# A change to a kernel

A Trainium2 kernel in raw Bass. Each change is traced through the code before it is run; then its result is given, and at the end why.

## The inputs

From the reference program:

~~~python
D_MODEL = 2048
BATCH = 1
SEQ = 256
DEPTH = 2
N_META = 16
N_A = DEPTH // 2
N_B = DEPTH - N_A
HG_KDIM = 128
HG_HEADS = D_MODEL // HG_KDIM
HG_FDIM = HG_HEADS * HG_KDIM
HG_VDIM = D_MODEL // HG_HEADS
CHUNK = 64
FOX_HEADS = 16
FOX_HDIM = D_MODEL // FOX_HEADS
Q_BLOCK = 128
EPS = 1e-6
MASK_VALUE = -1e30
DEPTH_2 = 1
HYENA_WIDTH = 1024
HYENA_ORDER = 2
HYENA_EMB = 33
HYENA_FILTER_HIDDEN = 64
HYENA_FAST_DECAY = 0.3
HYENA_SLOW_DECAY = 1.5
HYENA_TARGET = 1e-2
MLSTM_WIDTH = 1024
MLSTM_HEADS = 4
MLSTM_HEAD_DIM = MLSTM_WIDTH // MLSTM_HEADS
MLSTM_CHUNK = 128
N_MLSTM_GATES = 4 * MLSTM_HEADS
SHORT_CONV = 3
SHORT_CONV_CH = 3 * HYENA_WIDTH + 2 * MLSTM_WIDTH
IN_COLS = SHORT_CONV_CH + 2 * MLSTM_WIDTH + N_MLSTM_GATES + 2 * D_MODEL
FFN_HIDDEN = -(-8 * D_MODEL // (3 * 256)) * 256
RMS_EPS = 1e-6
_drawn_inputs = setup_inputs
def setup_inputs(seed=0):
    out = dict(first_inputs(seed))
    for name, value in second_inputs(seed + 1).items():
        if name != "x":
            out[name + "_2"] = value
    return out
def setup_inputs(seed=0):
    import zlib
    import numpy as np
    out = dict(_drawn_inputs(seed))
    spreads = {}
    factors = {'gamma_lb': 6.844,
     'a_norm': 3.129,
     'a_out_norm': 4.174,
     'kv_norm': 8.0,
     'fox_b_f': 4.451,
     'fox_k_norm': 8.0,
     'b_norm': 8.0,
     'b_q_norm': 8.0,
     'filt_freq1_2': 30.072,
     'filt_freq2_2': 30.968,
     'norm1_w_2': 8.0,
     'w_in_2': 3.483,
     'conv_w_2': 3.466,
     'conv_b_2': 64.0,
     'filt_w1_2': 3.624,
     'filt_b1_2': 4.386,
     'filt_w2_2': 3.616,
     'filt_b2_2': 8.0,
     'filt_w3_2': 3.584,
     'hyena_bias_2': 5.976,
     'mlstm_gate_bias_2': 64.0,
     'w_branch_a_2': 3.52,
     'w_branch_b_2': 64.0,
     'w_out_2': 3.473,
     'norm2_w_2': 64.0,
     'w_gate_up_2': 33.992,
     'w_down_2': 34.008}
    for name, (base, spread) in spreads.items():
        noise = np.random.default_rng([zlib.crc32(name.encode()), seed]).standard_normal(out[name].shape)
        drawn = base * np.exp(spread * noise) if base else spread * noise
        out[name] = jnp.asarray(drawn.astype(out[name].dtype))
    for name, factor in factors.items():
        out[name] = (out[name] * factor).astype(out[name].dtype)
    return out
~~~

## The kernel

This version passes the check below. Parts that the changes do not touch are left out, as marked.

~~~python
from contextlib import ExitStack
import numpy as np
import concourse.bass as bass
from concourse import mybir
F32 = mybir.dt.float32
F32R = mybir.dt.float32r
U32 = mybir.dt.uint32
ALU = mybir.AluOpType
ACT = mybir.ActivationFunctionType
X = mybir.AxisListType.X
P = 128
D = 2048
NT = D // P
META, SEQ = 16, 256
T = META + SEQ
HEADS = 16
# ... lines 17 to 30 left out
COLS = {}
# ... lines 32 to 36 left out
    COLS[_name] = _n
    _n += _w
NPARAM = _n
# ... lines 40 to 44 left out
class Product:
    chunks = 0
# ... lines 47 to 102 left out
        before = self.prologue + sum(a + b for a, b in self.fills[:i])
# ... lines 104 to 111 left out
    Product.chunks, Product.uses = 0, [0, 0]
# ... lines 113 to 129 left out
def program(nc, stream, h_in, params, consts, masks_a, mask_fox, mask_ml, dft, windows, z_pos, w1, w2, w3, gain_f, f_rows, out):
# ... lines 131 to 140 left out
    with ExitStack() as ctx:
        sems = {}
        def S(name):
            if name not in sems:
                sems[name] = ctx.enter_context(nc.semaphore(name))
            return sems[name]
        def sb(stack, name, shape, dt=F32):
            return stack.enter_context(nc.sbuf_tensor(name, shape, dt))
# ... lines 149 to 152 left out
        par = sb(ctx, "par", [P, NPARAM])
# ... lines 154 to 159 left out
        ident = cst[:, 0:128]
        ones = cst[:, 143:144]
        all_ones = ones.to_broadcast([P, P])
        PS = ctx.enter_context(nc.psum_tensor("PS", [P, 8, 512], F32))
# ... lines 164 to 193 left out
        with ExitStack() as ph:
            f_y = sb(ph, "f_y", [P, 2, D])
            f_gain = sb(ph, "f_gain", [P, D])
# ... lines 197 to 199 left out
        x_hi_flat = sb(ctx, "XH", [P, NT * T + 4 * STEP], F32R)
        x_lo_flat = sb(ctx, "XL", [P, NT * T + 4 * STEP], F32R)
        with ExitStack() as ph:
            AQ = sb(ph, "AQ", [P, NT, T])
# ... lines 204 to 216 stand in the diff
            BK = sb(ph, "BK", [P, NT, T])
            BV = sb(ph, "BV", [P, NT, T])
            BQ = sb(ph, "BQ", [P, NT, SEQ])
            BZ = sb(ph, "BZ", [P, NT, SEQ])
# ... lines 221 to 224 left out
            b_gq = sb(ph, "b_gq", [P, NT])
# ... lines 226 to 239 left out
        with ExitStack() as ph:
# ... lines 241 to 243 left out
            with ExitStack() as sub:
                MV = sb(sub, "MV", [P, HT, SEQ])
                QK = sb(sub, "QK", [P, 2 * HT, SEQ])
                ml_m = sb(sub, "ml_m", [P, 2, 2, SEQ])
                dftm = sb(sub, "dftm", [P, 4, 2, P])
# ... lines 249 to 283 left out
        def x_piece(flat, q, n):
            if n == T:
                return flat[:, WIDE + 4 * q * T:WIDE + 4 * (q + 1) * T].rearrange("p (k t) -> p k t", t=T)
            return flat[:, bass.ds(q * (4 * SEQ) + (KICK + STEP), 4 * SEQ)].rearrange("p (k t) -> p k t", t=SEQ)
        def x_parts(flat, q, n):
            whole = x_piece(flat, q, n)
# ... lines 290 to 295 stand in the diff
            return AZ[:, :, :] if g == 0 else AV[:, 4 * g - 4:4 * g, :]
        block = ctx.enter_context(nc.Block())
# ... lines 298 to 318 left out
        def follow(eng, q, chunk, before, parts, mid=lambda: None, at=2, early={}, late={}, ready=0, nth=2):
# ... lines 320 to 344 left out
        def _(sp):
# ... lines 346 to 350 left out
            sp.dma_start(par[:, 0:NT], params[:, 0:NT]).then_inc(S("params_landed"), 16)
# ... lines 352 to 362 left out
            sp.dma_start(par[:, NT:NPARAM], params[:, NT:NPARAM]).then_inc(S("params_landed"), 16)
# ... lines 364 to 369 left out
            for n, (tb, part) in enumerate(((0, 0), (0, 1), (1, 0), (1, 1))):
# ... lines 371 to 374 left out
                cols = slice(1024 * part, 1024 * part + 1024)
                sp.dma_start(out[tb, :, cols], f_y[:, tb, cols]).then_inc(S("stored"), 16)
            sp.wait_ge(S("stored"), 64)
# ... lines 378 to 389 stand in the diff
            gp.dma_start(f_w[:, 1, :], w2).then_inc(S("mlp_landed"), 16)
            gp.wait_ge(S("f_sum"), 2)
            for a, b in ((0, 144), (144, 416)):
                gp.dma_start(f_rows[:, a:b], F_row[:, 1, 0:b - a]).then_inc(S("f_stored"), 16)
            gp.wait_ge(S("f_stored"), 32)
            for h in range(HEADS):
                if h >= 2:
                    gp.wait_ge(S("b_logit"), 2 * (h - 1))
                gp.dma_start(b_G[h % 2][:, :], mask_fox).then_inc(S(f"b_bias{h % 2}"), 16)
                gp.wait_ge(S(f"b_bias{h % 2}"), 32 * (h // 2) + 16)
# ... lines 400 to 411 stand in the diff
                for part in range(2):
                    gp.wait_ge(S("y_k"), 2 * u + part + 1)
                    even, odd = y_EO[:, part, 0, :], y_EO[:, part, 1, :]
                    gp.tensor_tensor(y_K[:, part, 0, :], even, odd, ALU.add).then_inc(S("y_bins"), 1)
                    gp.tensor_tensor(y_K[:, part, 1, :], even, odd, ALU.subtract).then_inc(S("y_bins"), 1)
            filter_bins(0)
            gp.wait_ge(S("y_filt"), 4 * 2)
            gp.dma_start(w3_t[:, :, :], w3[1]).then_inc(S("w3_landed"), 16)
            gp.wait_ge(S("y_windowed"), 2 * 2)
            gp.dma_start(y_win[:, :, :], windows[:, :, 512:1024]).then_inc(S("window_landed"), 16)
# ... lines 422 to 428 stand in the diff
            def hi_part(flat, q, n, src):
                for dst, tiles in x_parts(flat, q, n):
                    ins = act.activation(dst, src[:, tiles, :], ACT.Copy)
                return ins
            def own(ins, name=None, count=None):
                if name is None:
                    n_self[0] += 1
                name, count = name or "act_own", count or n_self[0]
                ins.then_inc(S(name), 1)
                act.wait_ge(S(name), count)
            def chunk(q, p, gg, c):
# ... lines 440 to 442 left out
                act.activation(halves(hi, s, q.tokens, q.shift), raw_halves(s), ACT.Copy).then_inc(hi_ready, 1)
            def prep(k):
                act.wait_ge(landed[k % RING], 16 * (k // RING + 1))
                act.wait_ge(chunk_used, k + 1)
                act.activation(halves(hi, k % RING, tokens_of(k)), raw_halves(k % RING), ACT.Copy).then_inc(hi_ready, 1)
# ... lines 448 to 458 left out
            def squares(q, scratch, tok0, n):
                act.activation(scratch[:, 4 * q:4 * q + 4, 0:n], H[:, 4 * q:4 * q + 4, tok0:tok0 + n],
                               ACT.Square).then_inc(S("squares"), 1)
# ... lines 462 to 482 left out
            def filter_sine(layer):
                act.wait_ge(S("f_arg"), layer + 1)
                own(act.activation(h2_sum[0:FILT, :] if layer else f_t[:, 1, :], f_t[:, 0, :], ACT.Sin), "f_sin", layer + 1)
                if layer:
                    back = slice(FILT, 2 * FILT)
                    act.activation(h2_dif[0:FILT, :], h2_sum[0:FILT, :], ACT.Copy).then_inc(S("h2_ready"), 1)
                    act.activation(h2_sum[back, 1:SEQ], h2_sum[0:FILT, 1:SEQ], ACT.Copy).then_inc(S("h2_ready"), 1)
                    act.activation(h2_dif[back, 1:SEQ], h2_sum[0:FILT, 1:SEQ], ACT.Copy, scale=-1.0).then_inc(S("h2_ready"), 1)
            def a_piece(k):
                def do():
                    act.wait_ge(S("xg_ready"), 4 * k + 4)
                    act.activation(x_piece(x_hi_flat, k, T), AB[:, 4 * k:4 * k + 4, :], ACT.Copy).then_inc(S("xh_ready"), 1)
# ... lines 495 to 497 left out
            def a_opening():
                act.wait_ge(S("w_first"), 16)
                act.wait_ge(chunk_used, 1)
                act.activation(halves(hi, 0, T)[:, 0, :], raw_halves(0)[:, 0, :], ACT.Copy).then_inc(S("first_act"), 1)
                act.wait_ge(S("xg_ready"), 2)
                act.activation(x_piece(x_hi_flat, 0, T)[:, 0:2, :], AB[:, 0:2, :], ACT.Copy).then_inc(S("first_act"), 1)
                act.wait_ge(landed[0], 16)
                act.activation(halves(hi, 0, T)[:, 1, :], raw_halves(0)[:, 1, :], ACT.Copy).then_inc(hi_ready, 1)
                act.wait_ge(S("xg_ready"), 4)
                act.activation(x_piece(x_hi_flat, 0, T)[:, 2:4, :], AB[:, 2:4, :], ACT.Copy).then_inc(S("xh_ready"), 1)
# ... lines 508 to 511 left out
            def a_first_sums():
# ... lines 513 to 515 left out
                act.activation(gam[:, 3:5, :], gam[:, 1:3, :], ACT.Exp).then_inc(S("gam_exp"), 1)
# ... lines 517 to 523 left out
            def with_log(p, gg):
                quarter = 2 * (p - 4) + gg
                act.wait_ge(S("a_forget"), 4 * quarter + 4)
                act.activation(AB[:, 4 * quarter:4 * quarter + 4, :], AF[:, 4 * quarter:4 * quarter + 4, :],
                               ACT.Ln).then_inc(S("a_log"), 1)
            tail = follow(act, q, chunk, lambda: None,
# ... lines 530 to 545 stand in the diff
            def a_silu(g):
                act.wait_ge(S("a_zout"), 4 * g + 4)
                act.activation(a_gates(g), a_gates(g), ACT.Silu).then_inc(S("a_gate"), 1)
            def a_inverse(g):
# ... lines 550 to 552 left out
                act.activation(v, v, ACT.Exp, scale=-0.5).then_inc(S("a_inv"), 1)
# ... lines 554 to 562 left out
            act.wait_ge(S("a_summed"), HEADS)
            own(act.activation(dec[:, :, :], AB[:, :, 15::64], ACT.Exp), "a_decay", 1)
            act.wait_ge(S("a_cleared"), 1)
# ... lines 566 to 571 stand in the diff
            for i in range(HEADS):
                s = i % 2
                if 0 < i < HEADS - 1:
                    a_exps(i + 1)
# ... lines 576 to 585 stand in the diff
                if i >= 2:
                    a_out_copy(i - 2)
# ... lines 588 to 629 left out
            def b_log(n):
# ... lines 631 to 636 left out
                act.activation(b_roots(n // 8, w)[:, n % 8, :], PS[:, b_bank[n], 0:w], ACT.Ln, bias=eps_t[:, :],
                               scale=1.0 / P).then_inc(S("b_log"), 1)
# ... lines 639 to 876 left out
        def _(dve):
            n_self = [0]
            def own(ins, name=None, count=None):
                if name is None:
                    n_self[0] += 1
                name, count = name or "dve_own", count or n_self[0]
                ins.then_inc(S(name), 1)
                dve.wait_ge(S(name), count)
            def own_last(ins):
                n_self[0] += 1
                ins.then_inc(S("dve_own"), 1)
# ... lines 888 to 929 left out
            def input_pieces(name, i, gain, scratch, tok0, n, tail):
                pieces = [input_piece(name, scratch, n, k) for k in range(4)]
                def last():
# ... lines 933 to 1019 left out
            def a_first_sums():
# ... lines 1021 to 1023 left out
                dve.tensor_tensor(gam[:, 1, :], g0, gam[:, 0, :], ALU.subtract).then_inc(S("gam_diff"), 1)
                dve.tensor_tensor(gam[:, 2, :], g1, gam[:, 0, :], ALU.subtract).then_inc(S("gam_diff"), 1)
                dve.wait_ge(S("gam_exp"), 1)
                own(dve.tensor_tensor(gam[:, 0, :], gam[:, 3, :], gam[:, 4, :], ALU.add))
                own(dve.reciprocal(gam[:, 0, :], gam[:, 0, :]))
# ... lines 1029 to 1038 stand in the diff
                if (p, gg) == (0, 0):
                    a_first_sums()
                    a_clear()
                scaled(q, AQ, 0)(p, gg)
            def forget(p, gg):
                quarter = 2 * (p - 4) + gg
# ... lines 1045 to 1117 stand in the diff
                    .then_inc(S("a_zout"), 1)
            def a_finish(g):
# ... lines 1120 to 1130 left out
            for k in range(RING):
                if k == RING - 1:
# ... lines 1133 to 1144 stand in the diff
                if 0 < i < HEADS - 1:
                    a_diffs(i + 1)
                if i:
# ... lines 1148 to 1158 stand in the diff
                if i >= 1:
                    a_states(i - 1)
# ... lines 1161 to 1184 left out
            def b_input():
# ... lines 1186 to 1193 left out
                own(dve.tensor_tensor(F_row[:, 0, :], PS[0:HEADS, 0, 0:T], small[0:HEADS, 1, :], ALU.mult))
                dve.sem_inc(bank_free[0], 1)
# ... lines 1196 to 1203 stand in the diff
                own(dve.scalar_tensor_tensor(out=F_row[:, 4, :], in0=F_row[:, 0, :], scalar=0.0, in1=F_row[:, 3, :],
                                             op0=ALU.min, op1=ALU.subtract))
                own(dve.tensor_tensor_scan(F_row[:, 5, :], ones[0:HEADS, 0:1].to_broadcast([HEADS, T]), F_row[:, 4, :], 0.0,
# ... lines 1207 to 1228 left out
            def b_logits(h):
# ... lines 1230 to 1234 left out
                for i, (a, b) in enumerate(((0, 144), (144, 416))):
                    dve.scalar_tensor_tensor(out=b_L[s][:, a:b], in0=PS[:, 4, a:b],
                                             scalar=b_FQ[:, HEADS * i + h:HEADS * i + h + 1],
                                             in1=b_G[s][:, a:b], op0=ALU.add, op1=ALU.add).then_inc(S("b_logit"), 1)
# ... lines 1239 to 1321 left out
            def conv(dst_tiles, tile0):
                rest = MG[:, 2 * NT - GROUP:2 * NT, :]
                def after(p, gg):
# ... lines 1325 to 1333 left out
                    def col(name, j, k=0):
# ... lines 1335 to 1381 left out
            def mlstm(fill):
                def arguments(n):
# ... lines 1384 to 1387 left out
                    dve.tensor_tensor(m_NM[s][:, :, :], PS[:, 2, 0:SEQ].unsqueeze(1).to_broadcast([P, 2, SEQ]),
                                      ml_m[:, d, :, :], ALU.add).then_inc(S("m_arg"), 1)
# ... lines 1390 to 1409 left out
                def both_ways(h):
                    dve.wait_ge(S("m_fw"), 2 * h + 2)
                    if h:
                        dve.wait_ge(S("m_yt"), h)
                    for tb in range(2):
# ... lines 1415 to 1421 stand in the diff
                    if n == 0:
                        dve.memset(m_VT[:, :, :, 2 * P:2 * P + 1], 1.0).then_inc(S("m_ones"), 1)
# ... lines 1424 to 1439 left out
            def hyena():
                def windowed(u):
                    if u % 2 == 0:
                        dve.wait_ge(S("window_landed"), 16 * (u // 2 + 1))
                    for way, t in enumerate((y_SUM[:, :, :], y_FB[:, 0, :, :])):
# ... lines 1445 to 1447 left out
                        bank = filter_bank[u][way]
                        dve.tensor_tensor(t, PS[:, bank:bank + 2, :], y_win[:, :, :], ALU.mult).then_inc(S("y_windowed"), 1)
# ... lines 1450 to 1461 left out
                def spectra_product(u, part, between=lambda: None):
                    dve.wait_ge(S("y_bins"), 4 * u + 4)
                    cols = slice(SEQ * part, SEQ * part + SEQ)
# ... lines 1465 to 1479 left out
                def gated(u, part):
                    half, o = u // 2, u % 2
# ... lines 1482 to 1589 left out
            def final_last(tb):
                return dve.scalar_tensor_tensor(out=f_y[:, tb, 1536:D], in0=PS[:, 6 + tb, :], scalar=f_rs[:, 2, tb:tb + 1],
                                                in1=f_gain[:, 1536:D], op0=ALU.mult, op1=ALU.mult)
            def final_gain(p, gg):
                g = 2 * p + gg
# ... lines 1595 to 1601 stand in the diff
                    return
                dve.wait_ge(S("f_gained"), 3)
# ... lines 1604 to 1612 left out
        def _(pe):
# ... lines 1614 to 1617 left out
            def product(q, xh=x_hi_flat, xl=x_lo_flat, between={}, pieces=None, opening=False):
                def pair(p, first):
                    for gg in range(2):
                        pe.wait_ge(bank_free[gg], p + (q.use0[gg] + 1))
                        for c in range(q.k_chunks):
# ... lines 1623 to 1628 left out
                            for kk in range(2):
# ... lines 1630 to 1638 left out
                                for j in range(GROUP):
                                    col = slice(128 * j, 128 * j + 128)
# ... lines 1641 to 1652 left out
            def mini(m):
                pe.wait_ge(bank_free[0], m.use0[0] + 1)
                for c in range(2):
                    s = (m.c0 + c) % RING
                    pe.wait_ge(lo_ready, m.c0 + c + RING + 1)
                    for kk in range(8):
                        k = 8 * c + kk
                        col = slice(128 * kk, 128 * kk + 128)
# ... lines 1661 to 1663 left out
            def columns(q, chunk, bank, col0, kks=range(8), pieces=None):
# ... lines 1665 to 1669 left out
                for kk in kks:
# ... lines 1671 to 1673 left out
                    col = slice(128 * kk, 128 * kk + 128)
# ... lines 1675 to 1730 left out
            pe.wait_ge(S("eps_set"), 1)
            for _ in range(7):
# ... lines 1733 to 1786 stand in the diff
            def a_gate_units(first, n):
                for u in range(first, first + n):
# ... lines 1789 to 1797 left out
            for i in range(HEADS):
                if i >= 2:
# ... lines 1800 to 1805 stand in the diff
                    a_norms(i - 2)
# ... lines 1807 to 1814 left out
            product(prod["kv"], between={6: lambda: squares_sum(1, AB, T), 7: lambda: pe.wait_ge(S("rms_ready"), 2)})
# ... lines 1816 to 1857 left out
            def b_outputs(h):
                vt, pt = b_VT[h % 2], b_PT[h % 2]
# ... lines 1860 to 1990 left out
            def y_spectrum(bank, m, src, bias=()):
                for k in range(2):
                    flat = bias if k == 0 else ()
# ... lines 1994 to 2037 left out
            def branch_column(f):
# ... lines 2039 to 2043 left out
                for k in range(HT):
                    if f == 0 and k % 4 == 0:
                        pe.wait_ge(S("xl_ready"), q.x_ready + k // 4 + 1)
                    col = slice(128 * k, 128 * k + 128)
# ... lines 2048 to 2050 left out
            def y_back(u, part):
# ... lines 2052 to 2054 left out
                for j in (2 * part, 2 * part + 1):
                    for a in range(2):
                        col = SEQ * (j % 2) + 128 * a
                        for i, m in enumerate((sin_i, cos_i)):
                            w = (y_T[:, i, 0, :] if a else y_FB[:, 1, i, :])[:, 128 * j:128 * j + 128]
                            ins = pe.matmul(PS[:, y_back_bank[u] + part, col:col + 128], w,
                                            dftm[:, m, a, :], start=i == 0, stop=i == 1)
# ... lines 2062 to 2068 stand in the diff
            y_filter_sines(0)
            branch_column(0)
# ... lines 2071 to 2087 left out
            pe.wait_ge(S("branch_b"), NT)
# ... lines 2089 to 2102 left out
def constants():
    f = np.float32
# ... lines 2105 to 2115 stand in the diff
    qi = np.arange(P)[:, None]
    fox[:, 0:144] = np.where(np.arange(144)[None] <= META + qi, 0, MASKED)
    fox[:, 144:416] = np.where(np.arange(272)[None] <= META + 128 + qi, 0, MASKED)
# ... lines 2119 to 2128 left out
    dft = np.stack([np.cos(ang), np.sin(ang) * turned, np.cos(ang).T / SEQ, (np.sin(ang) * turned).T / SEQ])
    dft = dft.reshape(4, 2, P, 2, P)
    dft = np.concatenate([dft[:2, :, :, 0], dft[2:, 0].transpose(0, 2, 1, 3)]).transpose(2, 0, 1, 3).astype(f)
# ... lines 2132 to 2140 left out
def lay_out(v):
# ... lines 2142 to 2153 left out
    par = np.zeros((P, NPARAM), np.float32)
# ... lines 2155 to 2157 left out
    for name, key in (("a_norm", "a_norm"), ("a_out_norm", "a_out_norm"), ("kv_norm", "kv_norm"), ("k_norm", "fox_k_norm"),
                      ("b_norm", "b_norm"), ("q_norm", "b_q_norm"), ("norm1", "norm1_w_2"), ("norm2", "norm2_w_2"),
                      ("norm_f", "norm_f_w_2"), ("hyena_bias", "hyena_bias_2"), ("conv_b", "conv_b_2"),
                      ("conv_w", "conv_w_2")):
# ... lines 2162 to 2184 left out
~~~

## The check

Each version is built for the chip and then run in the instruction-level simulator with its race detector on. The run must end, and the outputs must be finite and agree with the reference within bounds. A version can fail by a data race, a semaphore race, a deadlock, NaN or inf, wrong values, a read of memory that it has not written, or a refusal by the build. The simulator fills memory that was never written with NaN and refuses most reads of bytes that still belong to an earlier tile. The race detector takes semaphore waits and drains, with what follows from them, as order. Queue order serves between TensorE's matmuls and transposes, except in the row-tile case below; on another engine it does not order a compute instruction's write after an earlier compute instruction's read, whatever the distance. It also counts as data races, when nothing orders them, two engines on one PSUM bank and 32-partition quadrant, reads included; two matmuls from different row tiles of one tiling mode into one bank and quadrant; and two Pool instructions in which different Q7 cores both read or both write the same 16 partitions, the cores being counted from each operand's start partition. A wait on an engine's compute instruction covers its earlier compute instructions. Most reads of SBUF or PSUM bytes last written under another tensor's name are refused, padding included.

## Change 1, to the kernel above

~~~diff
--- before.py
+++ after.py
@@ -204,13 +204,17 @@
             AF = sb(ph, "AF", [P, NT, T])
             AV = sb(ph, "AV", [P, NT, T])
             AZ = sb(ph, "AZ", [P, 4, T])
-            a_W = [sb(ph, f"a_W{s}", [P, 3, T]) for s in range(2)]
-            a_VT = [sb(ph, f"a_VT{s}", [P, 384]) for s in range(2)]
-            a_KT = [sb(ph, f"a_KT{s}", [P, 512]) for s in range(2)]
-            a_AM = [sb(ph, f"a_AM{s}", [P, T]) for s in range(2)]
-            a_SS = [sb(ph, f"a_SS{s}", [P, 4, 128]) for s in range(2)]
+            a_W = [sb(ph, f"a_W{s}", [P, 960]) for s in range(2)]
+            a_VT = [sb(ph, f"a_VT{s}", [P, SEQ]) for s in range(2)]
+            a_KT = [sb(ph, f"a_KT{s}", [P, 2, 128]) for s in range(2)]
+            a_AM = [sb(ph, f"a_AM{s}", [P, SEQ]) for s in range(2)]
+            a_SS = [sb(ph, f"a_SS{s}", [P, 2, 128]) for s in range(2)]
+            a_MW = sb(ph, "a_MW", [P, 4, HEADS * META])
+            a_MV = sb(ph, "a_MV", [P, HEADS * META])
+            a_MK = sb(ph, "a_MK", [P, 2, 128])
+            a_MA = sb(ph, "a_MA", [P, HEADS * META])
             AB = sb(ph, "AB", [P, NT, T])
-            a_m = sb(ph, "a_m", [P, 2, T])
+            a_m = sb(ph, "a_m", [P, 3, T])
             gam = sb(ph, "gam", [P, 7, NT])
             dec = sb(ph, "dec", [P, HEADS, 5])
         with ExitStack() as ph:
@@ -290,6 +294,16 @@
             if n == T or not isinstance(q, int) or q > 0:
                 return [(whole, slice(0, 4))]
             return [(x_tile(flat, 0, n).unsqueeze(1), slice(0, 1)), (whole[:, 1:4, :], slice(1, 4))]
+        def a_intra_part(h, i):
+            return a_W[h % 2][:, SEQ * i:SEQ * i + SEQ]
+        def a_chunk_keys(h):
+            return a_W[h % 2][:, 512:896].rearrange("p (c t) -> p c t", t=128)[:, :, 0:64]
+        def a_cross_queries(h):
+            return a_W[h % 2][:, 832:960].rearrange("p (c t) -> p c t", c=2)
+        def of_chunks(t, h):
+            return t[:, h, META:].rearrange("p (c t) -> p c t", c=4)
+        def per_head(flat):
+            return flat.rearrange("p (h t) -> p h t", h=HEADS)
         def a_gate(tile):
             return AZ[:, tile, :] if tile < 4 else AV[:, tile - 4, :]
         def a_gates(g):
@@ -378,12 +392,18 @@
         @block.gpsimd
         def _(gp):
             gp.wait_ge(S("h_landed3"), 16)
-            gp.dma_start(a_m[:, :, :], masks_a).then_inc(S("masks_a_landed"), 16)
+            gp.dma_start(a_m[:, :, :], masks_a).then_inc(S("tables_landed"), 16)
+            gp.wait_ge(S("a_decay"), 1)
             for h in range(HEADS):
                 gp.wait_ge(S("a_exp"), 4 * (h + 1))
-                w = a_W[h % 2]
-                gp.tensor_tensor(w[:, 2, :], AF[:, h, :], w[:, 2, :], ALU.mult).then_inc(S("a_state_in"), 1)
-                gp.tensor_tensor(AB[:, h, :], AQ[:, h, :], AB[:, h, :], ALU.mult).then_inc(S("a_state_in"), 1)
+                if h >= 2:
+                    gp.wait_ge(S("a_att"), h - 1)
+                x, queries, exps = a_cross_queries(h), of_chunks(AQ, h), of_chunks(AB, h)
+                gp.tensor_tensor(x, queries[:, 1::2, :], exps[:, 1::2, :], ALU.mult).then_inc(S("a_state_in"), 1)
+                gp.tensor_tensor(exps[:, 0::2, :], queries[:, 0::2, :], exps[:, 0::2, :], ALU.mult).then_inc(S("a_state_in"), 1)
+                gp.wait_ge(S("a_state_in"), 3 * h + 1)
+                gp.tensor_tensor(exps[:, 1::2, :], x, dec[:, h, 1:4:2].unsqueeze(2).to_broadcast([P, 2, 64]), ALU.mult)\
+                    .then_inc(S("a_state_in"), 1)
             gp.wait_ge(S("xl_ready"), x_split["b_in"])
             gp.dma_start(zp[:, :], z_pos).then_inc(S("mlp_landed"), 16)
             gp.dma_start(f_w[0:EMB, 0, :], w1).then_inc(S("mlp_landed"), 16)
@@ -400,12 +420,12 @@
                 gp.dma_start(b_G[h % 2][:, :], f_rows[h:h + 1, :].to_broadcast([P, 416]), accum_op=ALU.add)\
                     .then_inc(S(f"b_bias{h % 2}"), 16)
             gp.wait_ge(S("xl_ready"), x_split["w2"])
-            gp.dma_start(ml_m[:, :, :, :], mask_ml).then_inc(S("mask_ml_landed"), 16)
+            gp.dma_start(ml_m[:, :, :, :], mask_ml).then_inc(S("tables_landed"), 16)
             gp.wait_ge(S("m_vt"), 4)
             gp.dma_start(w3_t[:, :, :], w3[0]).then_inc(S("w3_landed"), 16)
             gp.dma_start(y_win[:, :, :], windows[:, :, 0:512]).then_inc(S("window_landed"), 16)
             gp.wait_ge(S("m_spread"), 2 * MH)
-            gp.dma_start(dftm[:, :, :, :], dft).then_inc(S("dft_landed"), 16)
+            gp.dma_start(dftm[:, :, :, :], dft).then_inc(S("tables_landed"), 16)
             def filter_bins(u):
                 if u:
                     gp.wait_ge(S("y_prod"), u)
@@ -422,7 +442,7 @@
             for u in range(1, 4):
                 filter_bins(u)
             gp.wait_ge(chunk_used, prod["down"].c0 + RING)
-            gp.dma_start(f_gain[:, :], gain_f).then_inc(S("gain_f_landed"), 16)
+            gp.dma_start(f_gain[:, :], gain_f).then_inc(S("tables_landed"), 16)
         @block.scalar
         def _(act):
             n_self = [0]
@@ -530,16 +550,31 @@
                           [(2, first(a_first_sums, through(q, AQ, 0, ACT.Silu, "a_act"))),
                            (2, through(q, AF, 2, ACT.Sigmoid, "a_act")), (2, with_log)], early=a_early, ready=1)
             def a_exps(h):
-                w = a_W[h % 2]
-                act.wait_ge(S("a_diff"), 4 * (h + 1))
-                own(act.activation(w[:, 1, :], w[:, 0, :], ACT.Exp, scale=-1.0), "a_exp", 4 * h + 1)
-                act.activation(w[:, 0, :], w[:, 0, :], ACT.Exp).then_inc(S("a_exp"), 1)
-                act.activation(w[:, 2, :], w[:, 2, :], ACT.Exp).then_inc(S("a_exp"), 1)
-                act.activation(AB[:, h, :], AB[:, h, :], ACT.Exp).then_inc(S("a_exp"), 1)
+                act.wait_ge(S("a_diff"), 2 * (h + 1))
+                w0, keys = a_intra_part(h, 0), a_chunk_keys(h)
+                own(act.activation(a_intra_part(h, 1), w0, ACT.Exp, scale=-1.0), "a_exp", 4 * h + 1)
+                act.activation(w0, w0, ACT.Exp).then_inc(S("a_exp"), 1)
+                act.activation(keys, keys, ACT.Exp).then_inc(S("a_exp"), 1)
+                act.activation(AB[:, h, META:], AB[:, h, META:], ACT.Exp).then_inc(S("a_exp"), 1)
+            def a_meta_exps():
+                act.wait_ge(S("a_meta_dve"), 1)
+                sums = AB[:, :, 0:META]
+                act.activation(per_head(a_MW[:, 0, :]), sums, ACT.Exp).then_inc(S("a_meta_act"), 1)
+                act.activation(per_head(a_MW[:, 1, :]), sums, ACT.Exp, scale=-1.0).then_inc(S("a_meta_act"), 1)
+                act.activation(a_MW[:, 2, :], a_MW[:, 2, :], ACT.Exp).then_inc(S("a_meta_act"), 1)
+                act.activation(per_head(a_MW[:, 3, :]), AV[:, :, 0:META], ACT.Copy).then_inc(S("a_meta_act"), 1)
+            def a_meta_values():
+                act.wait_ge(S("a_meta_pe"), 1)
+                act.activation(a_MV[:, :], PS[:, 0, SEQ:2 * SEQ], ACT.Copy).then_inc(S("a_meta_act"), 1)
+            def a_meta_out():
+                act.wait_ge(S("a_meta_pe"), 4)
+                o = per_head(PS[:, 7, SEQ:2 * SEQ])
+                act.activation(AF[:, :, 0:META], o, ACT.Square).then_inc(S("a_meta_act"), 1)
+                act.activation(AQ[:, :, 0:META], o, ACT.Copy).then_inc(S("a_meta_act"), 1)
             def a_out_copy(h):
                 act.wait_ge(S("a_o"), h + 1)
-                act.activation(AF[:, h, :], PS[:, 7, 0:T], ACT.Square).then_inc(S("a_oe"), 1)
-                act.activation(AQ[:, h, :], PS[:, 7, 0:T], ACT.Copy).then_inc(S("a_oe"), 1)
+                act.activation(AF[:, h, META:], PS[:, 7, 0:SEQ], ACT.Square).then_inc(S("a_oe"), 1)
+                act.activation(AQ[:, h, META:], PS[:, 7, 0:SEQ], ACT.Copy).then_inc(S("a_oe"), 1)
             def a_variance(h):
                 act.wait_ge(S("a_osum"), h + 1)
                 act.activation(AF[:, h, :], PS[:, 5, 0:T], ACT.Copy).then_inc(S("a_var"), 1)
@@ -566,6 +601,7 @@
             a_exps(0)
             for k in A_PLAN.first_preps[:2]:
                 prep(q.c0 + k)
+            a_meta_exps()
             a_exps(1)
             for k in A_PLAN.first_preps[2:]:
                 prep(q.c0 + k)
@@ -576,10 +612,13 @@
                 act.wait_ge(S("a_vt"), i + 1)
                 if i >= 2:
                     act.wait_ge(S("a_o"), i - 1)
-                act.activation(a_VT[s][:, 0:256], PS[:, 0, 128:384], ACT.Copy).then_inc(S("a_v"), 1)
-                act.activation(a_VT[s][0:16, 256:384], PS[0:16, 0, 0:128], ACT.Copy).then_inc(S("a_v"), 1)
+                act.activation(a_VT[s][:, :], PS[:, 0, 0:SEQ], ACT.Copy).then_inc(S("a_v"), 1)
                 for k in A_PLAN.prepared[i][0]:
                     prep(q.c0 + k)
+                if i == 0:
+                    a_meta_values()
+                if i == 1:
+                    a_meta_out()
                 if i == HEADS - 1:
                     for k in range(2):
                         prep(prod["a_out"].c0 + k)
@@ -1029,10 +1068,8 @@
                 own(dve.tensor_tensor(gam[:, 5, :], gam[:, 3, :], gam[:, 0, :], ALU.mult))
                 own(dve.tensor_scalar(gam[:, 6, :], gam[:, 5, :], -1.0, 1.0, ALU.mult, ALU.add))
             def a_clear():
-                for s in range(2):
-                    own_last(dve.memset(a_AM[s][:, :], 0.0))
-                    own_last(dve.memset(a_KT[s][:, :], 0.0))
-                    own_last(dve.memset(a_VT[s][:, 256:384], 0.0))
+                for t in (*a_AM, a_MA):
+                    own_last(dve.memset(t[:, :], 0.0))
                 own_wait()
                 dve.sem_inc(S("a_cleared"), 1)
             def with_sums(p, gg):
@@ -1045,73 +1082,79 @@
                 hs = range(4 * quarter, 4 * quarter + 4)
                 scaled(prod["a_in"], AV, 4)(p, gg)
                 if quarter == 0:
-                    dve.wait_ge(S("masks_a_landed"), 16)
+                    dve.wait_ge(S("tables_landed"), 16)
                 dve.wait_ge(S("a_act"), 8)
                 for h in hs:
                     dve.tensor_scalar(AF[:, h, :], AF[:, h, :], gam[:, 6, h:h + 1], gam[:, 5, h:h + 1],
                                       ALU.mult, ALU.add).then_inc(S("a_forget"), 1)
                 dve.wait_ge(S("a_log"), quarter + 1)
-                dve.tensor_scalar(AF[:, 4 * quarter:4 * quarter + 4, :], AF[:, 4 * quarter:4 * quarter + 4, :],
-                                  -1.0, 1.0, ALU.mult, ALU.add).then_inc(S("a_keys"), 1)
+                own_last(dve.tensor_scalar(AF[:, 4 * quarter:4 * quarter + 4, :], AF[:, 4 * quarter:4 * quarter + 4, :],
+                                           -1.0, 1.0, ALU.mult, ALU.add))
                 for h in hs:
                     dve.tensor_tensor_scan(AB[:, h, :], a_m[:, 1, :], AB[:, h, :], 0.0, ALU.mult, ALU.add)\
                         .then_inc(S("a_summed"), 1)
             tail = follow(dve, q, chunk, lambda: None, [(2, with_sums), (2, scaled(q, AF, 2)), (2, forget)], early=a_early, ready=1)
             def a_diffs(h):
-                w = a_W[h % 2]
                 if h >= 2:
                     dve.wait_ge(S("a_att"), h - 1)
-                chunks = AB[:, h, META:].rearrange("p (c t) -> p c t", c=4)
+                chunks = of_chunks(AB, h)
                 middle = AB[:, h, META + 31::64].unsqueeze(2).to_broadcast([P, 4, 64])
-                last = AB[:, h, META + 63::64].unsqueeze(2).to_broadcast([P, 4, 64])
-                dve.tensor_tensor(w[:, 0, META:].rearrange("p (c t) -> p c t", c=4), chunks, middle, ALU.subtract)\
+                last = AB[:, h, META + 63:T - 1:64].unsqueeze(2).to_broadcast([P, 3, 64])
+                dve.tensor_tensor(a_intra_part(h, 0).rearrange("p (c t) -> p c t", c=4), chunks, middle, ALU.subtract)\
                     .then_inc(S("a_diff"), 1)
-                dve.tensor_copy(w[:, 0, 0:META], AB[:, h, 0:META]).then_inc(S("a_diff"), 1)
-                dve.tensor_tensor(w[:, 2, META:].rearrange("p (c t) -> p c t", c=4), last, chunks, ALU.subtract)\
-                    .then_inc(S("a_diff"), 1)
-                dve.tensor_tensor(w[:, 2, 0:META], AB[:, h, META - 1:META].to_broadcast([P, META]), AB[:, h, 0:META],
-                                  ALU.subtract).then_inc(S("a_diff"), 1)
+                dve.tensor_tensor(a_chunk_keys(h), last, chunks[:, 0:3, :], ALU.subtract).then_inc(S("a_diff"), 1)
             def a_intra(h):
-                w = a_W[h % 2]
                 dve.wait_ge(S("a_exp"), 4 * (h + 1))
-                dve.tensor_tensor(w[:, 0, :], AQ[:, h, :], w[:, 0, :], ALU.mult).then_inc(S("a_intra"), 1)
-                dve.tensor_tensor(w[:, 1, :], AF[:, h, :], w[:, 1, :], ALU.mult).then_inc(S("a_intra"), 1)
+                w0, w1, keys = a_intra_part(h, 0), a_intra_part(h, 1), a_chunk_keys(h)
+                dve.tensor_tensor(w0, AQ[:, h, META:], w0, ALU.mult).then_inc(S("a_intra"), 1)
+                dve.tensor_tensor(w1, AF[:, h, META:], w1, ALU.mult).then_inc(S("a_intra"), 1)
+                dve.scalar_tensor_tensor(out=a_W[h % 2][:, 576:640], in0=AF[:, h, META:META + 64], scalar=dec[:, h, 2:3],
+                                         in1=keys[:, 0, :], op0=ALU.mult, op1=ALU.mult).then_inc(S("a_keys_in"), 1)
+                dve.wait_ge(S("a_keys_in"), 2 * h + 1)
+                dve.tensor_tensor(keys, of_chunks(AF, h)[:, 0:3, :], keys, ALU.mult).then_inc(S("a_keys_in"), 1)
+            def a_meta_diffs():
+                dve.wait_ge(S("a_summed"), HEADS)
+                dve.tensor_tensor(per_head(a_MW[:, 2, :]), AB[:, :, META - 1:META].to_broadcast([P, HEADS, META]),
+                                  AB[:, :, 0:META], ALU.subtract).then_inc(S("a_meta_dve"), 1)
+                dve.wait_ge(S("a_decay"), 1)
+                own(dve.tensor_tensor(dec[:, :, 4], dec[:, :, 1], dec[:, :, 2], ALU.mult))
+            def a_meta_inputs():
+                dve.wait_ge(S("a_meta_act"), 4)
+                for i, t in enumerate((AQ, AF, AF)):
+                    w = per_head(a_MW[:, i, :])
+                    dve.tensor_tensor(w, t[:, :, 0:META], w, ALU.mult).then_inc(S("a_meta_dve"), 1)
+            def a_meta_copies():
+                dve.wait_ge(S("a_meta_pe"), 3)
+                own(dve.tensor_copy(a_MK[:, :, :], PS[:, 2, SEQ:2 * SEQ].rearrange("p (g c) -> p g c", g=2)))
+                dve.copy_predicated(a_MA[:, :], a_m[:, 2, 0:SEQ].bitcast(U32), PS[:, 4, SEQ:2 * SEQ]).then_inc(S("a_meta_dve"), 1)
             causal = a_m[:, 0, :].bitcast(U32)
             def a_key_copy(h):
                 s = h % 2
                 dve.wait_ge(S("a_kt"), h + 1)
                 if h >= 2:
                     dve.wait_ge(S("a_ds"), h - 1)
-                dve.tensor_copy(a_KT[s][0:64, 0:256], PS[0:64, 2, 128:384]).then_inc(S("a_k"), 1)
-                dve.tensor_copy(a_KT[s][64:128, 256:384], PS[64:128, 2, 128:256]).then_inc(S("a_k"), 1)
-                dve.tensor_copy(a_KT[s][0:16, 384:512], PS[0:16, 2, 0:128]).then_inc(S("a_k"), 1)
+                dve.tensor_copy(a_KT[s][:, 0, :], PS[:, 2, 0:128]).then_inc(S("a_k"), 1)
+            def a_meta_key(h):
+                dve.tensor_scalar(a_KT[h % 2][:, 1, :], a_MK[:, h // 8, :], a_m[:, 2, SEQ + h % 8:SEQ + h % 8 + 1], None, ALU.mult)\
+                    .then_inc(S("a_k"), 1)
             def a_masked(h):
                 s = h % 2
                 dve.wait_ge(S("a_att"), h + 1)
                 if h >= 2:
                     dve.wait_ge(S("a_o"), h - 1)
-                dve.copy_predicated(a_AM[s][0:16, 0:16], causal[0:16, 0:16], PS[0:16, 4, 0:16])\
-                    .then_inc(S("a_am"), 1)
-                dve.copy_predicated(a_AM[s][:, 16:T], causal[:, 16:T], PS[:, 4, 16:T])\
-                    .then_inc(S("a_am"), 1)
+                dve.copy_predicated(a_AM[s][:, :], causal[:, 0:SEQ], PS[:, 4, 0:SEQ]).then_inc(S("a_am"), 1)
             def a_states(h):
                 ss = a_SS[h % 2]
                 dve.wait_ge(S("a_ds"), h + 1)
-                if h == 0:
-                    dve.wait_ge(S("a_decay"), 1)
                 if h >= 2:
                     dve.wait_ge(S("a_o"), h - 1)
-                own(dve.tensor_copy(ss[:, 0, :], PS[:, 6, 0:128]), "a_state", 4 * h + 1)
-                for c in range(1, 4):
-                    ins = dve.scalar_tensor_tensor(out=ss[:, c, :], in0=ss[:, c - 1, :], scalar=dec[:, h, c:c + 1],
-                                                   in1=PS[:, 6, 128 * c:128 * c + 128], op0=ALU.mult,
-                                                   op1=ALU.add)
-                    if c < 3:
-                        own(ins, "a_state", 4 * h + c + 1)
-                    else:
-                        ins.then_inc(S("a_state"), 1)
+                own(dve.tensor_copy(ss[:, 0, :], PS[:, 6, 0:128]), "a_state", 2 * h + 1)
+                dve.scalar_tensor_tensor(out=ss[:, 1, :], in0=ss[:, 0, :], scalar=dec[:, h, 4:5], in1=PS[:, 6, 128:SEQ],
+                                         op0=ALU.mult, op1=ALU.add).then_inc(S("a_state"), 1)
             def a_gate_out(tile):
                 dve.wait_ge(chunk_used, q.done(tile))
+                if tile == 4:
+                    dve.wait_ge(S("a_meta_act"), 4)
                 if tile >= 4:
                     dve.wait_ge(S("a_vt"), tile - 3)
                 dve.tensor_tensor(a_gate(tile), PS[:, 1 + 2 * (tile % 2), 0:T], small[:, 1, 0:T], ALU.mult)\
@@ -1133,12 +1176,14 @@
                     tail()
                 prep(q.c0 + k)
             a_diffs(0)
+            a_meta_diffs()
             a_intra(0)
             for tile in A_PLAN.tiles_at(0, 0):
                 a_gate_out(tile)
             for k in A_PLAN.first_preps[:2]:
                 prep(q.c0 + k)
             a_diffs(1)
+            a_meta_inputs()
             for k in A_PLAN.first_preps[2:]:
                 prep(q.c0 + k)
             for i in range(HEADS):
@@ -1148,11 +1193,16 @@
                     for tile in A_PLAN.tiles_at(i, 0):
                         a_gate_out(tile)
                 a_key_copy(i)
+                if i:
+                    a_meta_key(i)
                 a_masked(i)
                 if i + 1 < HEADS:
                     a_intra(i + 1)
                 for k in A_PLAN.prepared[i][0]:
                     prep(q.c0 + k)
+                if i == 0:
+                    a_meta_copies()
+                    a_meta_key(0)
                 if i == HEADS - 1:
                     for k in range(2):
                         prep(prod["a_out"].c0 + k)
@@ -1196,8 +1246,8 @@
                 own(dve.tensor_scalar(F_row[:, 0, :], F_row[:, 0, :], pc("b_f", 0, slice(0, HEADS)), None, ALU.add))
                 dve.scalar_tensor_tensor(out=F_row[:, 1, :], in0=F_row[:, 0, :], scalar=-1.0, in1=F_row[:, 0, :],
                                          op0=ALU.mult, op1=ALU.max).then_inc(S("f_abs"), 1)
-                dve.tensor_scalar(b_gq[:, :], par[:, COLS["q_norm"]:COLS["q_norm"] + NT], float(P) ** -0.5, None, ALU.mult)\
-                    .then_inc(S("b_gq"), 1)
+                own_last(dve.tensor_scalar(b_gq[:, :], par[:, COLS["q_norm"]:COLS["q_norm"] + NT], float(P) ** -0.5, None,
+                                           ALU.mult))
             q = prod["b_in"]
             def b_mid():
                 dve.wait_ge(S("f_ln"), 1)
@@ -1415,7 +1465,7 @@
                         dve.scalar_tensor_tensor(out=m_Y[:, tb, :], in0=PS[:, 6 + tb, 0:2 * P],
                                                  scalar=m_R[:, 2 * h + 1, tb:tb + 1], in1=m_FW[:, tb, :],
                                                  op0=ALU.mult, op1=ALU.add).then_inc(S("m_y"), 1)
-                dve.wait_ge(S("mask_ml_landed"), 16)
+                dve.wait_ge(S("tables_landed"), 32)
                 for n in range(2 * MH + 2):
                     if n < 2 * MH:
                         arguments(n)
@@ -1595,7 +1645,7 @@
                 if g < 3:
                     group_done(dve, prod["down"], p, gg)
                     if g == 0:
-                        dve.wait_ge(S("gain_f_landed"), 16)
+                        dve.wait_ge(S("tables_landed"), 64)
                     dve.tensor_tensor(f_y[:, :, 512 * g:512 * g + 512], PS[:, 2 * g:2 * g + 2, :],
                                       f_gain[:, 512 * g:512 * g + 512].unsqueeze(1).to_broadcast([P, 2, 512]), ALU.mult)\
                         .then_inc(S("f_gained"), 1)
@@ -1733,54 +1783,71 @@
                 pe.matmul(PS[:, 7, 0:SEQ], small[:, 0, 0:P], small[:, 0, 0:SEQ], start=True, stop=True)
             product(prod["a_in"], opening=True, between={6: squares_sum_first, 7: lambda: pe.wait_ge(S("rms_ready"), 1)})
             blocks = ((0, 16, 0), (16, 144, 0), (144, 272, 128))
-            def a_rows(t, blk):
-                return t[:, 128 * ((blk - 1) % 3):128 * ((blk - 1) % 3) + 128]
             q = prod["a_z"]
             def a_turn(h):
                 w = a_W[h % 2]
                 if h >= 1:
-                    pe.wait_ge(S("a_v"), 2 * h)
-                for blk, (a, b, _) in enumerate(blocks):
-                    ins = pe.transpose(PS[0:b - a, 0, 128 * blk:128 * blk + 128], AV[:, h, a:b], ident)
+                    pe.wait_ge(S("a_v"), h)
+                for blk in range(2):
+                    ins = pe.transpose(PS[:, 0, 128 * blk:128 * blk + 128], AV[:, h, META + 128 * blk:META + 128 * blk + 128], ident)
                 ins.then_inc(S("a_vt"), 1)
-                pe.wait_ge(S("a_state_in"), 2 * (h + 1))
-                if h >= 1:
-                    pe.wait_ge(S("a_k"), 3 * h)
-                for blk, (a, b, _) in enumerate(blocks):
-                    ins = pe.transpose(PS[0:b - a, 2, 128 * blk:128 * blk + 128], w[:, 2, a:b], ident)
-                ins.then_inc(S("a_kt"), 1)
                 pe.wait_ge(S("a_intra"), 2 * (h + 1))
                 if h >= 1:
-                    pe.wait_ge(S("a_am"), 2 * h)
-                for blk, (a, b, _) in enumerate(blocks):
-                    ins = pe.matmul(PS[0:b - a, 4, a:b], w[:, 1, a:b], w[:, 0, a:b], start=True, stop=True)
+                    pe.wait_ge(S("a_am"), h)
+                for blk in range(2):
+                    col = slice(128 * blk, 128 * blk + 128)
+                    pe.matmul(PS[:, 4, col], a_intra_part(h, 1)[:, col], a_intra_part(h, 0)[:, col], start=True, stop=True)
+                pe.wait_ge(S("a_keys_in"), 2 * (h + 1))
+                if h >= 1:
+                    pe.wait_ge(S("a_k"), 2 * h)
+                pe.transpose(PS[:, 2, 0:128], w[:, 576:704], ident).then_inc(S("a_kt"), 1)
+                pe.wait_ge(S("a_state_in"), 3 * h + 1)
+                for blk in range(2):
+                    ins = pe.matmul(PS[0:64, 4, 128 * blk + 64:128 * blk + 128], a_chunk_keys(h)[:, 2 * blk, :],
+                                    a_cross_queries(h)[:, blk, :], start=True, stop=True)
                 ins.then_inc(S("a_att"), 1)
+            def a_meta_turn():
+                pe.wait_ge(S("a_meta_dve"), 4)
+                for bank, i in ((0, 3), (2, 2), (4, 1)):
+                    for g in range(2):
+                        col = slice(128 * g, 128 * g + 128)
+                        out, w = PS[:, bank, SEQ + 128 * g:SEQ + 128 * g + 128], a_MW[:, i, col]
+                        ins = pe.transpose(out, w, ident) if i > 1 else pe.matmul(out, w, a_MW[:, 0, col], start=True, stop=True)
+                    ins.then_inc(S("a_meta_pe"), 1)
+            def a_meta_outputs():
+                pe.wait_ge(S("a_meta_act"), 5)
+                pe.wait_ge(S("a_meta_dve"), 5)
+                for g in range(2):
+                    col = slice(128 * g, 128 * g + 128)
+                    ins = pe.matmul(PS[:, 7, SEQ + 128 * g:SEQ + 128 * g + 128], a_MV[:, col], a_MA[:, col], start=True, stop=True)
+                ins.then_inc(S("a_meta_pe"), 1)
             def a_states(h):
                 kt, vt = a_KT[h % 2], a_VT[h % 2]
-                pe.wait_ge(S("a_k"), 3 * (h + 1))
-                pe.wait_ge(S("a_v"), 2 * (h + 1))
+                pe.wait_ge(S("a_k"), 2 * (h + 1))
+                pe.wait_ge(S("a_v"), h + 1)
+                if h == 0:
+                    pe.wait_ge(S("a_meta_act"), 5)
                 if h >= 1:
-                    pe.wait_ge(S("a_state"), 4 * h)
-                for c, key, blk in ((0, 3, 0), (1, 0, 1), (3, 1, 2), (2, 2, 1)):
-                    ins = pe.matmul(PS[:, 6, 128 * c:128 * c + 128], kt[:, 128 * key:128 * key + 128], a_rows(vt, blk),
-                                    start=True, stop=True)
-                ins.then_inc(S("a_ds"), 1)
+                    pe.wait_ge(S("a_state"), 2 * h)
+                pe.matmul(PS[:, 6, 0:128], kt[:, 1, :], a_MV[:, 128 * (h // 8):128 * (h // 8) + 128], start=True, stop=True)
+                pe.matmul(PS[:, 6, 128:SEQ], kt[:, 0, :], vt[:, 0:128], start=True, stop=True).then_inc(S("a_ds"), 1)
             def a_outputs(h):
                 vt, am, ss = a_VT[h % 2], a_AM[h % 2], a_SS[h % 2]
-                pe.wait_ge(S("a_am"), 2 * (h + 1))
-                pe.wait_ge(S("a_state"), 4 * (h + 1))
+                pe.wait_ge(S("a_am"), h + 1)
+                pe.wait_ge(S("a_state"), 2 * (h + 1))
+                pe.wait_ge(S("a_state_in"), 3 * (h + 1))
                 if h >= 1:
                     pe.wait_ge(S("a_oe"), 2 * h)
-                for blk, (a, b, _) in enumerate(blocks):
-                    ins = pe.matmul(PS[:, 7, a:b], a_rows(vt, blk), am[:, a:b], start=True, stop=blk == 0)
-                    if blk:
-                        for half in range(2):
-                            c = 2 * (blk - 1) + half
-                            cols = slice(a + 64 * half, a + 64 * half + 64)
-                            ins = pe.matmul(PS[:, 7, cols], ss[:, c, :], AB[:, h, cols], start=False, stop=half == 1)
+                for blk in range(2):
+                    col = slice(128 * blk, 128 * blk + 128)
+                    pe.matmul(PS[:, 7, col], vt[:, col], am[:, col], start=True, stop=False)
+                    ins = pe.matmul(PS[:, 7, col], ss[:, blk, :], AB[:, h, META + 128 * blk:META + 128 * blk + 128],
+                                    start=False, stop=True)
                 ins.then_inc(S("a_o"), 1)
             def a_norms(h):
                 pe.wait_ge(S("a_oe"), 2 * (h + 1))
+                if h == 0:
+                    pe.wait_ge(S("a_meta_act"), 7)
                 if h >= 1:
                     pe.wait_ge(S("a_var"), h)
                 pe.matmul(PS[:, 5, 0:T], all_ones, AF[:, h, :], start=True, stop=True).then_inc(S("a_osum"), 1)
@@ -1800,6 +1867,10 @@
                     a_outputs(i - 2)
                 a_turn(i)
                 done = a_gate_units(done, A_PLAN.fills[i][0])
+                if i == 0:
+                    a_meta_turn()
+                if i == 1:
+                    a_meta_outputs()
                 if i >= 1:
                     a_states(i - 1)
                 if i >= 2:
@@ -2062,7 +2133,7 @@
                 ins.then_inc(S("y_inv"), 1)
             y_filters(0)
             m_turn(MH - 1)
-            pe.wait_ge(S("dft_landed"), 16)
+            pe.wait_ge(S("tables_landed"), 48)
             y_filter_cosines(0)
             pe.wait_ge(S("m_out"), MH)
             y_turn(0)
@@ -2105,11 +2176,12 @@
     consts = np.zeros((P, 160), f)
     consts[:, 0:128] = np.eye(P)
     consts[:, 128 + 15] = 1
-    masks_a = np.zeros((P, 2, T), f)
+    masks_a = np.zeros((P, 3, T), f)
     s = np.arange(P)[:, None]
     t = np.arange(P)[None]
-    masks_a[:16, 0, 0:16] = (s <= t)[:16, :16]
-    masks_a[:, 0, 16:144] = masks_a[:, 0, 144:272] = (s <= t) & (s // 64 == t // 64)
+    masks_a[:, 0, 0:128] = masks_a[:, 0, 128:256] = s <= t
+    masks_a[:, 2, 0:128] = masks_a[:, 2, 128:256] = (s <= t) & (s // META == t // META)
+    masks_a[:, 2, 256:264] = s // META == np.arange(8)[None]
     masks_a[:, 1] = 1
     masks_a[:, 1, META::64] = 0
     fox = np.zeros((P, 416), f)
~~~

### Trace

1. Hunks in order.
   - Buffers: `a_W` is flat 960; `a_VT`, `a_KT`, `a_AM`, `a_SS` shrink; `a_MW`, `a_MV`, `a_MK`, `a_MA` are new; `a_m` has three planes.
   - Helpers: views of `a_W` at 0:256, 256:512, key slots and 832:960.
   - Pool: one `tables_landed` for four DMAs; three products per head on `a_state_in`.
   - ScalarE: new exps; `a_meta_exps`, `a_meta_values` (bank 0, columns 256:512) and `a_meta_out` (bank 7, columns 256:512).
   - VectorE: `a_clear`, `a_diffs`, `a_intra`, meta functions (banks 2 and 4, columns 256:512), two states per head; `a_keys` and `b_gq` become `own_last`.
   - TensorE: `a_turn`, `a_meta_turn`, `a_meta_outputs`, `a_states`, `a_outputs`.
   - Host masks.

2. Space. Per parity the old sum is 816+384+512+272+512 = 2496 floats and the new one 960+4·256 = 1984, so 1024 floats are saved over two. Added are 1024+3·256 = 1792, plus 272 for `a_m`. Net growth is 1040 floats, 4160 bytes per partition; the total cannot be formed from the printed lines.

3. `tables_landed`: can a wait be met by another DMA? The mask DMA brings 16, and VectorE waits for it before `a_forget`. Pool passes `a_exp`, which follows from that, before issuing `mask_ml`. VectorE waits 32; the next DMA follows `m_spread`. TensorE waits 48, and the last DMA follows `chunk_used` in `down`. The increments appear serialised; the `m_spread` lines are left out. No fault is shown.

4. Layout of `a_W`. `a_chunk_keys` gives 512:576, 640:704, 768:832; the scaled key goes to 576:640; queries take 832:960. Nothing overlaps. The transpose of 576:704 joins chunk 0 times `dec[2]` with chunk 1. In `a_intra` the scaled key reads `keys[:, 0, :]` before the in-place multiply, and `dve.wait_ge(S("a_keys_in"), 2 * h + 1)` orders that overwrite. Reuse at head h follows `a_att` ≥ h-1, incremented after the transpose and both cross matmuls. This closes.

5. Algebra. `dec` holds exp at 15, 79, 143, 207, 271. Index 4 becomes `dec1*dec2`, so `ss[1] = ss[0]*dec4 + (K0*dec2 + K1)` is the state before chunk 2. Odd chunk queries get `dec1` and `dec3`. Cross matmuls replace the quadrant s<64, t≥64, with keys 0 and 2. The mask `s <= t` keeps that quadrant and discards the other off-diagonal one. Meta masks separate heads of 16 and select `h % 8`. The values agree with the old recurrence.

6. Pool for h=0: product one brings `a_state_in` to 1, and the third waits 1 before reading `x` and overwriting the odd `exps`. At h=1 it waits 4, covering head 0's read of `x` before h=2 reuses it. `dec` is covered by `a_decay`. All operands are SBUF and start at partition 0. This closes.

7. Initialisation and removed counts. `a_KT` is now wholly written by `a_key_copy` and `a_meta_key`; `a_AM` and `a_MA` are cleared. `AF` keys no longer signal `a_keys`, but `a_meta_diffs` waits `a_summed` ≥ 16, later on VectorE. Unseen waits on `a_keys` or `b_gq` cannot be judged.

8. Deadlock at the start. `a_meta_diffs` brings `a_meta_dve` to 1, `a_meta_exps` brings `a_meta_act` to 4, and `a_meta_inputs` brings `a_meta_dve` to 4. TensorE then runs `a_meta_turn`, giving `a_meta_pe` 3; ScalarE gives 5; VectorE gives `a_meta_dve` 5 and `a_k` 2, which `a_turn(1)` needs. `a_meta_out` follows `a_meta_pe` 4 in trip 1 and precedes `a_norms(0)`. No cycle appears.

9. PSUM banks at i=0. After `a_turn(0)` ScalarE reads `PS[:, 0, 0:SEQ]`, and VectorE reads bank 2 in `a_key_copy(0)` and bank 4 in `a_masked(0)`. `a_meta_turn` writes columns 256:512 of banks 0, 2 and 4 behind `pe.wait_ge(S("a_meta_dve"), 4)`. That count came from `a_meta_inputs`, before VectorE's loop, so it covers none of the three reads. No wait on `a_v`, `a_k` or `a_am` stands there. The Trainium skill's PSUM page says that disjoint columns of one bank and quadrant still collide. Does `a_gate_units` in between order them? Its waits are left out; only waits on those reads or on work issued after them could do so.

10. Next trip. `a_meta_copies` reads bank 4 in `copy_predicated`, incrementing `a_meta_dve` to 5. `a_turn(1)` writes bank 4 after `a_intra` ≥ 4 and `a_am` ≥ 1. Both come from VectorE instructions before `a_meta_copies`: `a_masked(0)` and `a_intra(1)`. The wait `a_k` ≥ 2, which would cover the read, stands after those matmuls. Bank 0 has the same gap: `a_turn(1)` writes after `a_v` ≥ 1, given by the `a_VT` copy, while `a_meta_values` reads bank 0 later on ScalarE and signals only `a_meta_act` 5, which TensorE awaits after `a_turn(1)`.

11. Bank 7. In trip 1 `a_meta_outputs` writes columns 256:512, and `a_meta_out` reads them twice. In trip 2 `a_outputs(0)` writes columns 0:256 after `a_am` ≥ 1, `a_state` ≥ 2, `a_state_in` ≥ 3. None descends from `a_meta_act` 6 or 7; the wait for 7 is in `a_norms(0)`, afterwards. For h=0 there is no `a_oe` wait. The pair is unordered in the printed code.

12. Could the gate fill close steps 9 to 11? `prepared[i][0]` follows the reads of step 9 on both engines, but precedes `a_meta_values`, `a_meta_copies` and `a_meta_out`. Closing all would need fills that wait for each read or for work issued after it. The plan and lines 1807 to 1814 are left out. A preparation waits for an earlier chunk's use, so it plausibly runs ahead of the matmuls; that is not proven.

13. Weighing. Layout, algebra, counts and deadlock checks close. Four bank hand-offs lack a direct wait, and the first met is `a_meta_turn` against the reads of `a_turn(0)`'s results. The forecast is a PSUM bank data race, with the hidden gate schedule the only way out.

Verdict before the run: it fails with a data race (chance of passing: 20 in 100).

### Result

The version failed with a data race.

~~~text
PsumBankConflict: PSUM bank conflict (core 0): PE WRITE(PS) and the earlier Activation READ(PS) both use PSUM bank 0, partitions 0-31, and nothing orders them: the earlier instruction is Activation instruction #142 and engine PE is only synchronized with Activation instructions through #135.
Prior Instruction I-706 : ACT Activation wait:S[a_vt]>=1 out=[dt.float32@a_VT0_set:[[256, 128], [1, 256]]] in=[dt.float32@PS_set:[[4096, 128], [1, 256]], 0, 1, 0] func=ActivationFunctionType.Copy  update:S[a_v]++1
Current Instruction I-8705 :  PE Matmult wait:S[a_meta_dve]>=4 out=[dt.float32@PS_set+256:[[4096, 128], [1, 128]]] in=[dt.float32@cst_set:[[160, 128], [1, 128]], dt.float32@a_MW_set+768:[[1024, 128], [1, 128]]] start_tensor_calc=True stop_tensor_calc=True is_transpose=True tile_size=(128, 128) tile_position=(0, 0) 
~~~

## Trying a fix

Step 9 found it: I-8705 is `a_meta_turn`'s first transpose into bank 0, behind only `a_meta_dve` ≥ 4; I-706 is the `a_VT0` copy, Activation #142, while PE is synchronized through #135. Each hand-off in steps 9 to 11 needs its reader's count before the write.

~~~diff
--- before.py
+++ after.py
@@ -1789,4 +1789,7 @@
                 if h >= 1:
                     pe.wait_ge(S("a_v"), h)
+                if h == 1:
+                    pe.wait_ge(S("a_meta_act"), 5)
+                    pe.wait_ge(S("a_meta_dve"), 5)
                 for blk in range(2):
                     ins = pe.transpose(PS[:, 0, 128 * blk:128 * blk + 128], AV[:, h, META + 128 * blk:META + 128 * blk + 128], ident)
@@ -1809,4 +1812,7 @@
             def a_meta_turn():
                 pe.wait_ge(S("a_meta_dve"), 4)
+                pe.wait_ge(S("a_v"), 1)
+                pe.wait_ge(S("a_k"), 1)
+                pe.wait_ge(S("a_am"), 1)
                 for bank, i in ((0, 3), (2, 2), (4, 1)):
                     for g in range(2):
@@ -1837,4 +1843,6 @@
                 pe.wait_ge(S("a_state"), 2 * (h + 1))
                 pe.wait_ge(S("a_state_in"), 3 * (h + 1))
+                if h == 0:
+                    pe.wait_ge(S("a_meta_act"), 7)
                 if h >= 1:
                     pe.wait_ge(S("a_oe"), 2 * h)
~~~

The three first counts cover the readers of banks 0, 2 and 4; 5 and 5 cover the meta reads before `a_turn(1)`, and 7 covers bank 7 before `a_outputs(0)`. Each awaited instruction depends only on TensorE work already issued, so no cycle is visible. The new risk is a preparation before `a_meta_values` or `a_meta_out` that needs later chunks, though `a_k` and `a_state` likely required those already. A second fault in left-out lines remains possible. Chance of passing: 80 in 100.

The patched version passed the check.

The run confirms that the added waits order the bank hand-offs; the patched version was not run on a chip. They cure the fault and keep the change whole, but no hunk was tested alone. Grouped early, they also hold bank 0's writes for the readers of banks 2 and 4, which bank 0 does not need. The wait for 7 in `a_norms(0)` is now redundant. The forecast's remark on preparations guessed at left-out lines.

## Why change 1 failed

The deciding rule, from the check and the Trainium skill's PSUM page, is that two engines on one bank and quadrant need order even at disjoint columns. Before the change, `a_turn` alone wrote banks 0, 2 and 4 in the head loop, each behind the previous head's reader count. The fault could matter on a chip: the page gives `PSUM_COLLISION` and wrong read data when such accesses overlap.

The trace in hindsight. Step 9 decided it, and the message bears it out for bank 0. The result settles its doubt about `a_gate_units` there: the unseen waits gave no order to that read. Banks 2 and 4 in step 9, and the hand-offs of steps 10 and 11, were not reported by any run; the patched version guards them all, so its pass does not show which of them would have failed alone. Step 13 miscounted: steps 9 to 11 list six unguarded hand-offs, over four banks. They are three into banks 0, 2 and 4 before `a_meta_turn`, two in banks 4 and 0 before `a_turn(1)`, and one in bank 7. Steps 3, 7 and 12 rested on left-out lines, and step 12 called early preparation only plausible.

To carry over. When a change puts a new product into spare columns of a PSUM bank in use, check that a wait, or what follows from one, orders the writer after the other engine's last read of that bank and quadrant, and orders the next writer there after the new product's reader.
